# A change to a kernel

A Trainium2 kernel in raw Bass. Each change is traced through the code before it is run; then its result is given, and at the end why.

## The inputs

From the reference program:

~~~python
D_MODEL = 1024
BATCH = 1
SEQ = 2048
DEPTH = 1
DEC_BATCH = 8
DEC_SEQ = 8
PAST_LEN = 4096
PAGE_SIZE = 128
MIX_WIDTH = D_MODEL
ATT_HEADS = 8
ATT_KV_HEADS = 2
ATT_HEAD_DIM = 64
ATT_GROUP = ATT_HEADS // ATT_KV_HEADS
WINDOW = 128
ATT_BLOCK = WINDOW
ATT_SCALE = ATT_HEAD_DIM ** -0.5
ML_HEADS = 4
ML_V_DIM = 128
ML_QK_DIM = 64
ML_CHUNK = 64
ML_SCALE = ML_QK_DIM ** -0.5
D_FF = 2816
CONV_W = 3
EPS = 1e-6
ATT_Q_W = ATT_HEADS * ATT_HEAD_DIM
ATT_KV_W = ATT_KV_HEADS * ATT_HEAD_DIM
ML_QK_W = ML_HEADS * ML_QK_DIM
ML_V_W = ML_HEADS * ML_V_DIM
IN_WIDTH = ATT_Q_W + 2 * ATT_KV_W + 2 * ML_QK_W + 2 * ML_V_W + 2 * ML_HEADS
kernel_name = "hymba_swa_sink_mlstm_convffn_step"
_drawn_inputs = setup_inputs
def setup_inputs(seed: int = 0) -> dict:
    key = jax.random.key(seed)
    ks = jax.random.split(key, 24)
    f32 = jnp.float32
    nrm = lambda k, shape, s: jax.random.normal(k, shape, f32) * s
    b_gates = jnp.concatenate([
        nrm(ks[11], (DEPTH, ML_HEADS), 0.1),
        3.0 + nrm(ks[12], (DEPTH, ML_HEADS), 0.5)], axis=-1)
    return {
        "x_prompt": nrm(ks[0], (BATCH, SEQ, D_MODEL), 1.0),
        "x_sample": nrm(ks[1], (DEC_BATCH, DEC_SEQ, D_MODEL), 1.0),
        "cache_attn_k": nrm(ks[2], (DEPTH, DEC_BATCH, WINDOW, ATT_KV_HEADS, ATT_HEAD_DIM), 1.0),
        "cache_attn_v": nrm(ks[3], (DEPTH, DEC_BATCH, WINDOW, ATT_KV_HEADS, ATT_HEAD_DIM), 1.0),
        "state_mlstm_C": nrm(ks[4], (DEPTH, DEC_BATCH, ML_HEADS, ML_V_DIM, ML_QK_DIM), 0.1),
        "state_mlstm_n": nrm(ks[5], (DEPTH, DEC_BATCH, ML_HEADS, ML_QK_DIM), 0.1),
        "state_mlstm_m": nrm(ks[6], (DEPTH, DEC_BATCH, ML_HEADS), 1.0),
        "cache_ffn_conv": nrm(ks[7], (DEPTH, DEC_BATCH, CONV_W - 1, D_FF), 1.0),
        "norm_mix_w": 1.0 + nrm(ks[8], (DEPTH, D_MODEL), 0.02),
        "w_in": nrm(ks[9], (DEPTH, D_MODEL, IN_WIDTH), D_MODEL ** -0.5),
        "b_gates": b_gates,
        "q_norm_w": 1.0 + nrm(ks[13], (DEPTH, ATT_HEAD_DIM), 0.02),
        "k_norm_w": 1.0 + nrm(ks[14], (DEPTH, ATT_HEAD_DIM), 0.02),
        "sinks": nrm(ks[15], (DEPTH, ATT_HEADS), 0.5),
        "ml_norm_w": 1.0 + nrm(ks[16], (DEPTH, ML_V_W), 0.02),
        "w_out": nrm(ks[17], (DEPTH, MIX_WIDTH, D_MODEL), MIX_WIDTH ** -0.5),
        "norm_ffn_w": 1.0 + nrm(ks[18], (DEPTH, D_MODEL), 0.02),
        "w_ffn_in": nrm(ks[19], (DEPTH, D_MODEL, 2 * D_FF), D_MODEL ** -0.5),
        "conv_w": nrm(ks[20], (DEPTH, CONV_W, D_FF), CONV_W ** -0.5),
        "conv_b": nrm(ks[21], (DEPTH, D_FF), 0.02),
        "w_down": nrm(ks[22], (DEPTH, D_FF, D_MODEL), D_FF ** -0.5),
    }
def setup_inputs(seed=0):
    import zlib
    import numpy as np
    out = dict(_drawn_inputs(seed))
    spreads = {}
    factors = {'q_norm_w': 8.0,
     'k_norm_w': 2.9,
     'sinks': 64.0,
     'ml_norm_w': 6.984,
     'norm_ffn_w': 2.904,
     'conv_b': 5.636}
    for name, (base, spread) in spreads.items():
        noise = np.random.default_rng([zlib.crc32(name.encode()), seed]).standard_normal(out[name].shape)
        drawn = base * np.exp(spread * noise) if base else spread * noise
        out[name] = __import__('jax').numpy.asarray(drawn.astype(out[name].dtype))
    for name, factor in factors.items():
        out[name] = (out[name] * factor).astype(out[name].dtype)
    return out
~~~

## The kernel

This version passes the check below. Parts that the changes do not touch are left out, as marked.

~~~python
from contextlib import ExitStack
import concourse.bass as bass
from concourse import mybir
F32 = mybir.dt.float32
F32R = mybir.dt.float32r
ALU = mybir.AluOpType
ACT = mybir.ActivationFunctionType
AX = mybir.AxisListType.X
P = 128
D = 1024
KC = D // P
SEQ = 2048
NT = SEQ // P
SB, ST = 8, 8
NS = SB * ST
HQ, HKV, HD = 8, 2, 64
GQ = HQ // HKV
WIN = 128
MH, MQK, MV = 4, 64, 128
MVE = MV + 1
FF = 2816
FC = FF // P
CW = 3
# ... lines 24 to 27 left out
ATT_W = HQ * HD + 2 * HKV * HD
# ... lines 29 to 31 left out
MLQ = MH * MQK
MLV = MH * MV
ML_W = 2 * MLQ + 2 * MLV
GATES = 2 * MH
IN_W = ATT_W + ML_W + GATES
ML_G = 3
ML_GW = ML_W // ML_G
ML_SAMPLE_AT = 14
class Tile:
    def __init__(self, i, c):
        self.i, self.c, self.p = i, c, c % 2
    @property
    def n(self):
        return 2 * self.i + self.c
    @property
    def h(self):
        return self.i + self.c // 2
    def __add__(self, k):
        return Tile(self.i, self.c + k)
    def __sub__(self, k):
        return Tile(self.i, self.c - k)
def wait(eng, sem, value):
    if isinstance(value, int) and value <= 0:
        return
    eng.wait_ge(sem, value)
class Steps:
    def __init__(self, sem, per=1):
        self.sem, self.per = sem, per
    def mark(self, ins):
        ins.then_inc(self.sem, 1)
    def wait(self, eng, tile, step=None):
        step = self.per - 1 if step is None else step
        wait(eng, self.sem, self.per * tile.n + step + 1)
class Landed:
    def __init__(self, sems, per=1):
        self.sems, self.per = sems, per
    def mark(self, dma, tile):
        dma.then_inc(self.sems[tile.p], 16)
    def wait(self, eng, tile):
        wait(eng, self.sems[tile.p], 16 * self.per * (tile.h + 1))
def mm3(nc, out, a_hi, a_lo, b_hi, b_lo, first, last):
    nc.tensor.matmul(out, a_hi, b_hi, start=first, stop=False)
    nc.tensor.matmul(out, a_hi, b_lo, start=False, stop=False)
    return nc.tensor.matmul(out, a_lo, b_hi, start=False, stop=last)
# ... lines 76 to 85 stand in the diff
        at = (self.nc.sbuf_base + 31) // 32 * 32
        raw = self.sb(f"{name}_raw", shape)
        return raw, self.nc.alloc_sbuf_tensor_at(f"{self.tag}_{name}_lo", shape, F32R, offset=at)
    def sem(self, name):
        self.sems.append(self.nc.alloc_semaphore(name=f"{self.tag}_{name}"))
        return self.sems[-1]
    def steps(self, name, per=1):
        return Steps(self.sem(name), per)
    def landed(self, name, per=1):
        return Landed([self.sem(f"{name}0"), self.sem(f"{name}1")], per)
# ... lines 96 to 98 left out
class Weight:
    def __init__(self, keep, name, width, gates=0):
        self.width, self.main = width, width - gates
        at = (keep.nc.sbuf_base + 31) // 32 * 32
        self.offset = at
        raw = keep.sb(f"{name}_raw", [P, KC * width])
        self.raw = raw[:, :].rearrange("p (c n) -> p c n", c=KC)
        self.lo_buf = keep.nc.alloc_sbuf_tensor_at(f"{keep.tag}_{name}_lo", [P, KC * width], F32R, offset=at)
        self.lo = self.lo_buf[:, :].rearrange("p (c n) -> p c n", c=KC)
        self.landed = [keep.sem(f"{name}_landed{n}") for n in range(KC // 2)]
        self.gates_landed = keep.sem(f"{name}_gates_landed")
    def load(self, sp, src):
        for c in range(KC):
            sp.dma_start(self.raw[:, c, 0:self.main], src[c * P:(c + 1) * P, :]).then_inc(self.landed[c // 2], 16)
    def load_gates(self, sp, src):
        sp.dma_start(self.raw[:, :, self.main:self.width], src.rearrange("(c p) n -> p c n", p=P)).then_inc(self.gates_landed, 16)
    def use(self, k, name):
        self.hi_buf = k.sb(f"{name}_hi", [P, KC * self.width], F32R)
        self.hi = self.hi_buf[:, :].rearrange("p (c n) -> p c n", c=KC)
        self.sems(k, name)
    def use_over(self, k, offset):
# ... lines 120 to 122 left out
        self.sems(k, "next")
    def sems(self, k, name):
# ... lines 125 to 151 left out
class MlstmStart:
    POOL_CHUNKS, DVE_CHUNKS = (1, 4), (0, 2, 3, 5, 6, 7)
    def __init__(self, ahead, m_dram):
        self.w = Weight(ahead, "ml_w", ML_W)
        self.h_in = ahead.landed("ml_h_in")
        self.proj = ahead.steps("ml_proj", ML_G)
        self.z_ready = ahead.steps("ml_z_ready", ML_G)
        self.os = ahead.sb("os", [P, 4, HD])
        self.os_out = ahead.sem("os_out")
        self.gz = ahead.sb("gz", [P, 2, NT + 1, MH])
        self.m_dram = m_dram
    def use_over(self, k, w_offset, h_offset, x_offset):
        self.w.use_over(k, w_offset)
        self.h_offset, self.z_offset = h_offset, x_offset
        self.hh = k.nc.alloc_sbuf_tensor_at("att_next_hh", [P, 2, 2, D], F32R, offset=h_offset)
        self.z = k.nc.alloc_sbuf_tensor_at("att_next_z", [P, 2, ML_W], F32, offset=x_offset)
        self.cols_offset = x_offset + 2 * ML_W * 4
        self.cols = k.nc.alloc_sbuf_tensor_at("att_next_cols", [P, 5 * NT * MH], F32, offset=self.cols_offset)
        self.rows = k.nc.alloc_sbuf_tensor_at("att_next_rows", [P, 5 * P], F32, offset=self.cols_offset + 5 * NT * MH * 4)
    def load_h(self, sp, h_dram, t):
        self.h_in.mark(sp.dma_start(self.hh[:, t.p, :, :].bitcast(F32), h_dram[bass.ds(t.n, 1)].rearrange("a p b n -> (a p) b n")), t)
    def project_hi(self, nc, pe, bank, c):
        if c == 0:
            self.h_in.wait(pe, Tile(0, 0))
        pe.wait_ge(self.w.rounded, c + 1)
        at = slice(c * P, (c + 1) * P)
        for part in range(2):
            for g in range(ML_G):
                nc.tensor.matmul(bank[g][:, :], self.hh[:, 0, part, at], self.w.hi[:, c, g * ML_GW:(g + 1) * ML_GW],
                                 start=c == 0 and part == 0, stop=False)
    def project_lo(self, nc, pe, bank, c):
        at = slice(c * P, (c + 1) * P)
        if c in self.POOL_CHUNKS:
            pe.wait_ge(self.w.split_pool, self.POOL_CHUNKS.index(c) + 1)
        else:
            pe.wait_ge(self.w.split, self.DVE_CHUNKS.index(c) + 1)
        for g in range(ML_G):
            ins_ = nc.tensor.matmul(bank[g][:, :], self.hh[:, 0, 0, at], self.w.lo[:, c, g * ML_GW:(g + 1) * ML_GW],
                                    start=False, stop=c == KC - 1)
            if c == KC - 1:
                self.proj.mark(ins_)
    def keep_z(self, nc, act, bank, g):
        t = Tile(0, 0)
        self.proj.wait(act, t, g)
        self.z_ready.mark(nc.scalar.activation(self.z[:, 0, g * ML_GW:(g + 1) * ML_GW], bank[g][:, :], ACT.Copy))
def store_os(sp, o_dram, start):
# ... lines 198 to 205 left out
class Rooms:
    def __init__(self, nc, base):
        self.nc, self.base, self.end = nc, base, 0
# ... lines 209 to 215 left out
class OutStart:
    def __init__(self, nc, k, base):
        r = self.rooms = Rooms(nc, base)
        self.SET, self.T_SET = KC * 2 * P * 4, 3 * KH * P * 4
        self.A_BYTES = 7 * KH * HM * 4
        self.A_TAIL = self.A_BYTES - 7 * KH * GROUPS[0].H * 4
        self.at_b_hi0, self.at_t_hi0, self.at_small = r.room(self.SET), r.room(self.T_SET), r.room(832)
        self.at_w = r.room(2 * KC * D * 4 + 32)
        self.at_b1 = r.room(2 * self.SET + 2 * self.T_SET)
        self.at_a, self.at_a_hi = r.room(self.A_BYTES), r.room(self.A_BYTES)
        self.at_b0, self.at_t0 = r.room(self.SET), r.room(self.T_SET)
        chunks = lambda a: a[:, :].rearrange("p (c n) -> p c n", c=KC)
        self.w_raw, self.w_lo = (chunks(a) for a in r.twin("w", self.at_w, [P, KC * D]))
        self.w_hi = chunks(r.put("w_hi", self.at_w + KC * D * 4, [P, KC * D], F32R))
        self.o = r.put("o", self.at_a, [P, 2, D])
        self.x1 = r.put("x1", self.at_a_hi + self.A_BYTES - self.A_TAIL, [P, 2, D])
        self.norm_w = r.put("norm_w", self.at_b1, [P, D])
        self.o_hi = [r.put(f"o_hi{n}", self.at_b1 + (12 + 8 * n) * D, [P, D], F32R) for n in range(2)]
        self.o_lo = [r.put(f"o_lo{n}", self.at_b1 + (16 + 8 * n) * D, [P, D], F32R) for n in range(2)]
        self.w_landed = [k.sem(f"w_landed{n}") for n in range(KC // 2)]
        self.w_rounded, self.w_ready, self.norm_in = k.sem("w_rounded"), k.sem("w_ready"), k.sem("norm_in")
        self.o_in, self.x_in = k.landed("o_in"), k.landed("x_in")
        self.o_turned, self.o_rounded, self.o_split = k.steps("o_turned", 2), k.steps("o_rounded", 2), k.steps("o_split", 2)
        self.proj = k.steps("proj", 2)
        self.ml_o_out, self.state_out = k.landed("ml_o_out"), k.sem("state_out")
    def load_o(self, sp, p, o_dram):
        self.o_in.mark(sp.dma_start(self.o[0:p.rows, p.p, :], o_dram[p.row:p.row + p.rows, :]), p)
# ... lines 243 to 257 left out
    def turn_o(self, nc, pe, banks, ident):
        p = Position(0)
        self.o_in.wait(pe, p)
        for b in range(2):
            for c in range(4):
                ins_ = nc.tensor.transpose(banks[b][:, c * P:(c + 1) * P], self.o[:, 0, (b * 4 + c) * P:(b * 4 + c + 1) * P], ident[:, :])
# ... lines 264 to 284 left out
class Constants:
    def __init__(self, nc, C, ins, k):
        self.nc, self.C, self.ins = nc, C, ins
        self.built, self.landed, self.mix_in = k.sem("built"), k.sem("landed"), k.sem("mix_in")
        self.count = 0
    def load_mix(self, sp):
        sp.dma_start(self.C["norm_mix"][:, :], self.ins["norm_mix_w"][0:1, :].partition_broadcast(P)).then_inc(self.mix_in, 16)
    def load(self, sp):
        nc, C, ins, landed = self.nc, self.C, self.ins, self.landed
        for dst, src in (
            (C["q_norm"], ins["q_norm_w"][0:1, :].partition_broadcast(P)),
            (C["k_norm"], ins["k_norm_w"][0:1, :].partition_broadcast(P)),
            (C["ml_norm"], ins["ml_norm_w"][0:1, :].partition_broadcast(P)),
            (C["gate_bias"], ins["b_gates"][0:1, :].partition_broadcast(P)),
        ):
            sp.dma_start(dst[:, :], src).then_inc(landed, 16)
        for n in range(4):
            at = SLOT_HEAD[2 * n]
            sp.dma_start(C["sinks"][:, 2 * n:2 * n + 2], ins["sinks"][0:1, at:at + 2].partition_broadcast(P)).then_inc(landed, 16)
        with nc.allow_non_contiguous_dma(reason="a few gate biases and sinks"):
            sp.dma_start(C["sink_rows"][0:GQ, :], ins["sinks"][0, :].rearrange("(k j) -> j k", j=GQ)).then_inc(landed, 16)
        self.loads = 16 * 9
# ... lines 307 to 313 left out
    def build_first(self, pool):
        nc, C = self.nc, self.C
        self.done(nc.gpsimd.memset(C["ident"][:], 0.0))
        self.done(nc.gpsimd.memset(C["mhalf"][:], -0.5))
        self.select(pool, C["ident"][:, :], [[-1, P]], 0, 1, 1.0)
    FIRST = 3
    ALL = 26
    def build_rest(self, pool):
        nc, C = self.nc, self.C
# ... lines 323 to 337 left out
        self.select(pool, C["mask_s8"][:, :], [[-1, WIN + ST]], WIN, 1, NEG, op=ALU.is_ge)
        self.select(pool, C["blk"][:, :], [[-ST, SB]], 0, 1, 0.0, op=ALU.is_ge, in_=C["ones"][0:NS, 0:SB])
# ... lines 340 to 348 stand in the diff
        h_offset = (nc.sbuf_base + 31) // 32 * 32
        h_hi = k.sb("h_hi", [P, 2, D], F32R)
# ... lines 351 to 357 left out
        z = k.sb("z", [P, 2, ATT_W])
# ... lines 359 to 424 left out
        o_ready = k.steps("o_ready")
# ... lines 426 to 447 left out
        def h_bank(t, b):
# ... lines 449 to 455 stand in the diff
                x_normed.wait(sp, t - 2)
# ... lines 457 to 460 left out
            def store_h(t):
                h_split.wait(sp, t)
                cols = slice(0, D)
                if t.c == NT:
                    for part, src in ((0, h_hi), (1, h_lo)):
                        h_out.mark(sp.dma_start(h_dram[NT, :, part, :].rearrange("p (c r) -> p c r", c=KC)[:, :, 0:NS],
                                                src[:, t.p, :].bitcast(F32).rearrange("p (c r) -> p c r", c=KC)[:, :, 0:NS]), t)
                    return
                h_out.mark(sp.dma_start(h_dram[bass.ds(t.n, 1), :, 0, :].rearrange("a p n -> (a p) n"), h_hi[:, t.p, cols].bitcast(F32)), t)
                h_out.mark(sp.dma_start(h_dram[bass.ds(t.n, 1), :, 1, :].rearrange("a p n -> (a p) n"), h_lo[:, t.p, cols].bitcast(F32)), t)
            def store_o(t):
                o_ready.wait(sp, t)
                o_out.mark(sp.dma_start(o_dram[bass.ds(t.n * P, P), 0:QW], o[:, t.p, :]), t)
# ... lines 474 to 476 left out
            w.load(sp, ins["w_in"][0][:, 0:ATT_W])
            with nc.allow_non_contiguous_dma(reason="eight gate columns"):
                w.load_gates(sp, ins["w_in"][0][:, IN_W - GATES:IN_W])
            const.load(sp)
            def load_caches():
                sp.dma_start(ck[:, :, :], ins["cache_attn_k"][0].rearrange("b s k d -> s b (k d)")).then_inc(s_in, 16)
                sp.dma_start(cv[:, :, :], ins["cache_attn_v"][0].rearrange("b s k d -> s b (k d)")).then_inc(s_in, 16)
                for b_ in range(SB):
                    for cache, out in ((ins["cache_attn_k"], outs["k_sample"]), (ins["cache_attn_v"], outs["v_sample"])):
                        sp.dma_start(out[0, b_, 0:WIN - ST].rearrange("s k d -> s (k d)"),
                                     cache[0, b_, ST:WIN].rearrange("s k d -> s (k d)")).then_inc(s_out, 16)
            def period(t):
# ... lines 489 to 495 left out
                if static and t.c == 1:
                    load_ahead(sp)
# ... lines 498 to 503 left out
            start.load_h(sp, h_dram, Tile(0, 0))
            start.load_h(sp, h_dram, Tile(0, 1))
            z_ready.wait(sp, samp)
            for b_ in range(SB):
                sp.dma_start(vnew[:, b_, :], z[b_ * ST:(b_ + 1) * ST, samp.p, QW + KVW:ATT_W]).then_inc(s_vnew, 16)
            store_o(Tile(0, NT - 2))
            sp.wait_ge(g_dve, 15)
            sp.dma_start(start.m_dram.rearrange("t (h p) -> (t h) p", h=MH), g_neg).then_inc(g_out, 16)
            sp.dma_start(outs["m_prompt"][0], g_starts[:, GR:GR + MH]).then_inc(g_out, 16)
# ... lines 513 to 515 left out
            sp.dma_start(outs["v_prompt"][0, 0].rearrange("s k d -> s (k d)"), v[:, last.c % 3, :]).then_inc(v_out, 16)
            for b_ in range(SB):
                sp.dma_start(outs["v_sample"][0, b_, WIN - ST:WIN].rearrange("s k d -> s (k d)"),
                             z[b_ * ST:(b_ + 1) * ST, samp.p, QW + KVW:ATT_W]).then_inc(s_out, 16)
            qk_normed.wait(sp, samp)
            for b_ in range(SB):
                sp.dma_start(outs["k_sample"][0, b_, WIN - ST:WIN].rearrange("s k d -> s (k d)"),
# ... lines 523 to 531 left out
        @block.tensor
        def _(pe):
            def turn_h(t):
# ... lines 535 to 539 left out
                for b in range(2):
                    for c in range(4):
                        ins_ = nc.tensor.transpose(h_bank(t, b)[:, c * P:c * P + r],
                                                   hn[0:r, (b * 4 + c) * P:(b * 4 + c + 1) * P], C["ident"][0:r, 0:r])
# ... lines 544 to 563 left out
            def turn_p(t, first=False, banks=range(4)):
                s_exp.wait(pe, t, banks[0] // 2)
                for b in banks:
                    for hh in range(2):
                        h = 2 * b + hh
                        for part in ((1,) if first else (0, 1)):
                            at = hh * 256 + part * P
                            ins_ = nc.tensor.transpose(bank[4 + b][:, at:at + P],
                                                       s[:, h * 256 + part * P:h * 256 + (part + 1) * P], C["ident"][:, :])
# ... lines 573 to 577 left out
                    ins_ = nc.tensor.transpose(bank[2][:, j * P:j * P + r], qn[0:r, j * P:(j + 1) * P], C["ident"][0:r, 0:r])
                qk_turned.mark(ins_)
                qk_turned.mark(nc.tensor.transpose(bank[3][:, 0:r], kn[0:r, :], C["ident"][0:r, 0:r]))
# ... lines 581 to 634 left out
                ins_ = nc.tensor.transpose(bank[2][0:GR, n * P:(n + 1) * P], gz[:, n, 0:NT, :].rearrange("p t h -> p (t h)"), C["ident"][:, :])
# ... lines 636 to 642 left out
                    ins_ = nc.tensor.transpose(bank[b][:, c * P:(c + 1) * P], ck[:, b * 4 + c, :], C["ident"][:, :])
# ... lines 644 to 646 left out
            o_ready.wait(pe, last - 1)
            for j in range(GQ):
                ins_ = nc.tensor.transpose(bank[2][:, j * P:j * P + NS], qn[0:NS, j * P:(j + 1) * P], C["ident"][0:NS, 0:NS])
            qk_turned.mark(ins_)
            qk_turned.mark(nc.tensor.transpose(bank[3][:, 0:NS], kn_s[:, :], C["ident"][0:NS, 0:NS]))
# ... lines 652 to 672 left out
                ins_ = nc.tensor.transpose(bank[4][0:1, n * GR:(n + 1) * GR], src[:, P - 1:P], C["ident"][0:GR, 0:GR])
# ... lines 674 to 677 left out
            nc.tensor.transpose(bank[4][0:GR, 2 * GR:2 * GR + 1], g_starts[:, 0:GR], C["ident"][0:1, 0:1]).then_inc(g_pe, 1)
# ... lines 679 to 683 left out
                nc.tensor.transpose(bank[6][:, g * P:(g + 1) * P], ss[:, g, 0:WIN], C["ident"][:, :])
                ins_ = nc.tensor.transpose(bank[7][0:ST, g * P:(g + 1) * P], ss[:, g, WIN:WIN + ST], C["ident"][:, :])
# ... lines 686 to 691 left out
                nc.tensor.transpose(bank[5][:, n * GR:(n + 1) * GR], g_r[n], C["ident"][0:GR, 0:GR])
# ... lines 693 to 695 left out
            o_ready.wait(pe, last)
# ... lines 697 to 706 left out
        def _(act):
# ... lines 708 to 758 left out
            def period(t):
                static = isinstance(t.i, int)
                ahead = not (static and t.c + 2 > NT)
# ... lines 762 to 798 left out
        def _(dve):
# ... lines 800 to 908 left out
            def decays():
                dve.wait_ge(g_act, 3)
                nc.vector.tensor_scalar(g_diag, C["ident"][0:GR, 0:GR], g_r[1][:, P - 1:P], None, ALU.mult).then_inc(g_dve, 1)
# ... lines 912 to 934 left out
            def period(t):
                static = isinstance(t.i, int)
                ahead = not (static and t.c + 2 > NT)
                if ahead:
                    var_x(t + 2)
                if ahead:
# ... lines 941 to 945 left out
                if ahead:
# ... lines 947 to 1000 left out
        @block.gpsimd
        def _(pool):
            def rstd_x(t):
                r = rows(t)
                x_var.wait(pool, t)
                x_rstd.mark(nc.gpsimd.tensor_tensor(xr[0:r, :], xvar[0:r, :], C["mhalf"][0:r, 0:1], ALU.pow))
            def keep_v(t):
                r = rows(t)
                v_kept.mark(nc.gpsimd.tensor_tensor(v[0:r, t.c % 3, :], z[0:r, t.p, QW + KVW:ATT_W], C["ones"][0:r, 0:KVW], ALU.mult))
# ... lines 1010 to 1014 left out
            def rstd_z(t):
                r = rows(t)
                z_var.wait(pool, t)
                z_rstd.mark(nc.gpsimd.tensor_tensor(qr[0:r, :], qvar[0:r, :], C["mhalf"][0:r, :], ALU.pow))
# ... lines 1019 to 1037 left out
            def period(t):
# ... lines 1039 to 1044 left out
                if static and t.c == NT - 1:
                    qk_turned.wait(pool, t)
                    pool.dma_start(outs["k_prompt"][0, 0].rearrange("s k d -> s (k d)"), kn[:, :]).then_inc(k_out, 16)
# ... lines 1048 to 1059 stand in the diff
        k.sb("w_rest", [P, (start.h_offset - w.hi_offset) // 4 - KC * w.width])
        assert (nc.sbuf_base + 31) // 32 * 32 == start.h_offset
        k.sb("hh", [P, 2, 2, D], F32R)
        assert (nc.sbuf_base + 31) // 32 * 32 == start.z_offset
        k.sb("z", [P, 2, ML_W])
# ... lines 1065 to 1078 left out
        CT = k.sb("CT", [P, 2, MVE])
# ... lines 1080 to 1107 left out
        h_done = k.steps("h_done")
# ... lines 1109 to 1115 left out
        o_ready = k.steps("o_ready")
        o_out = first.ml_o_out
        state_zero = k.sem("state_zero")
        prompt_turned, prompt_kept = k.sem("prompt_turned"), k.sem("prompt_kept")
# ... lines 1120 to 1144 left out
        R = k.sb("rows", [MH, 4, NS])
# ... lines 1146 to 1157 left out
        Cp = k.sb("Cp", [P, 2 * P])
# ... lines 1159 to 1162 left out
            ins_.then_inc(ev[name], 1)
        DELTA = (6, 4, 2, 3)
# ... lines 1165 to 1171 stand in the diff
                if n >= 2:
                    capped.wait(sp, Tile(0, n - 2))
                sp.dma_start(neg_m[:, n % 2, :], start.m_dram[n:n + 1, :].partition_broadcast(P)).then_inc(m_in[n % 2], 16)
            def load_h(t):
                proj.wait(sp, t - 2)
                dst = hh[:, t.p, :, :].bitcast(F32)
                if is_sample(t):
                    cut = lambda x_: x_.rearrange("p a (c r) -> p (a c) r", r=P)[:, :, 0:NS]
                    h_in.mark(sp.dma_start(cut(dst), cut(h_dram[NT])), t)
                else:
                    n = token_tile(t)
                    h_in.mark(sp.dma_start(dst, h_dram[n:n + 1].rearrange("a p b n -> (a p) b n")), t)
            def store_o(t):
                o_ready.wait(sp, t)
                r, at = rows(t), token_tile(t) * P
                o_out.mark(sp.dma_start(o_dram[at:at + r, QW:QW + MLV], o[0:r, t.p, :]), t)
# ... lines 1188 to 1193 left out
            store_os(sp, o_dram, start)
            def store_sample_state():
                sp.wait_ge(ev["mscan"], SB)
                with nc.allow_non_contiguous_dma(reason="32 stabilisers"):
                    sp.dma_start(outs["m_sample"][0].rearrange("b h -> h b"),
                                 m_s[:, :].rearrange("h (b t) -> h b t", t=ST)[:, :, ST - 1]).then_inc(ev["out"], 16)
                sp.wait_ge(ev["nn"], 2)
                sp.dma_start(outs["n_sample"][0].rearrange("b h d -> b (h d)"), nn[:, :]).then_inc(ev["out"], 16)
                for hd in range(MH):
                    sp.wait_ge(ev["Cn"], hd + 1)
                    sp.dma_start(outs["C_sample"][0, :, hd].rearrange("b v d -> v b d"), Cn[:, hd]).then_inc(ev["out"], 16)
            def load_out_start():
# ... lines 1206 to 1208 left out
                first.load_o(sp, Position(0), o_dram)
                first.load_w(sp, ins)
                first.load_o(sp, Position(1), o_dram)
# ... lines 1212 to 1230 left out
        @block.tensor
        def _(pe):
# ... lines 1233 to 1243 left out
            def turn(t):
                r = rows(t)
                state.wait(pe, t - 1)
                for n in range(4):
                    ins_ = nc.tensor.transpose(bank[2][:, n * P:n * P + r], z[0:r, t.p, QM + n * P:QM + (n + 1) * P], C["ident"][0:r, 0:r])
                turned.mark(ins_)
            def scores(t):
# ... lines 1251 to 1256 left out
                for j in range(2):
                    for n in range(2):
                        part, at = slice(n * MQK, (n + 1) * MQK), slice(j * P, (j + 1) * P)
                        ins_ = nc.tensor.matmul(bank[(4, 7)[n]][:, j * MVE:(j + 1) * MVE], q_T[part, at], CT[part, j, :], start=True, stop=True)
# ... lines 1261 to 1272 left out
            def turn_gates():
                inter_kept.wait(pe, samp - 1)
                for n in range(2):
                    ins_ = nc.tensor.transpose(bank[4][0:MH, n * NS:(n + 1) * NS], gz[0:NS, n, NT, :], C["ident"][0:NS, 0:NS])
                sig(ins_, "gates_turned")
            def turn_states(q):
                for n in range(4):
                    b_, j = (4 * q + n) // 2, (4 * q + n) % 2
                    ins_ = nc.tensor.transpose(bank[5 + q % 2][:, n * P:(n + 1) * P],
                                               C0[:, b_ * MH + 2 * j:b_ * MH + 2 * j + 2, :].rearrange("v h d -> v (h d)"), C["ident"][:, :])
                sig(ins_, "C0_turned")
            def turn_normalisers():
                for j in range(2):
                    ins_ = nc.tensor.transpose(bank[7][:, j * SB:(j + 1) * SB], n0[:, j * P:(j + 1) * P], C["ident"][0:SB, 0:SB])
# ... lines 1287 to 1302 left out
                    nc.tensor.transpose(bank[7][0:NS, n * MH:(n + 1) * MH], R[:, n, :], C["ident"][0:MH, 0:MH])
# ... lines 1304 to 1306 left out
                sig(nc.tensor.transpose(bank[7][0:SB, 16 + MH * SB:16 + MH * SB + MH], sc, C["ident"][0:MH, 0:MH]), "spread")
# ... lines 1308 to 1332 left out
                    ins_ = nc.tensor.transpose(bank[5][0:NS, hd * P:(hd + 1) * P], iT[:, hd, :], C["ident"][:, :])
# ... lines 1334 to 1345 left out
                    ins_ = nc.tensor.transpose(bank[4][:, j * P:(j + 1) * P], CT[:, j, 0:MV], C["ident"][:, :])
# ... lines 1347 to 1393 left out
        def _(act):
# ... lines 1395 to 1418 left out
            def keep_inter(t):
                inter.wait(act, t)
                h_done.wait(act, t - 1)
# ... lines 1422 to 1445 left out
            def keep_num_s():
                h_done.wait(act, samp - 1)
# ... lines 1448 to 1493 left out
            nc.scalar.activation(Cp[:, :], bank[4][:, 0:2 * P], ACT.Copy).then_inc(prompt_kept, 1)
        @block.vector
        def _(dve):
# ... lines 1497 to 1542 left out
            def gate_out(t):
                r = rows(t)
                o_exp.wait(dve, t)
                o_ready.wait(dve, t - 1)
# ... lines 1547 to 1717 left out
        @block.gpsimd
        def _(pool):
# ... lines 1720 to 1733 left out
            def square_h(t):
                r = rows(t)
                o_ready.wait(pool, t - 1)
                h_done.wait(pool, t)
                h_square.mark(nc.gpsimd.tensor_tensor(hq[0:r, :], h[0:r, :], h[0:r, :], ALU.mult))
            def rstd_h(t):
# ... lines 1740 to 1742 left out
                h_rstd.mark(nc.gpsimd.tensor_tensor(hr[0:r, :], hvar[0:r, :], C["mhalf"][0:r, 0:MH], ALU.pow))
# ... lines 1744 to 1747 left out
            def period(t):
                keep_v(t)
                weigh_k(t)
                square_h(t)
                rstd_h(t)
# ... lines 1753 to 1759 stand in the diff
    def __add__(self, k):
        return Position(self.c + k)
# ... lines 1762 to 1784 left out
class Group:
    def __init__(self, index, base, prompt, samples, item):
        self.index, self.base, self.pn, self.sample = index, base, prompt, samples > 0
        self.TG = prompt + samples
        self.H = self.TG // 2
        self.ntile = (self.TG + P - 1) // P
        self.items = [(j, g) for j in range(self.ntile) for g in range(2)]
        self.NI = len(self.items)
        self.item = item
        self.ahead = 6 if self.sample else 4
# ... lines 1795 to 1798 left out
NP = FC // 2
# ... lines 1800 to 1806 left out
B11, B21, B22, T1, T2, T3, T4 = range(7)
PRODUCTS = ((A11, B11, 0), (S2, T2, 1), (A12, B21, 0), (S3, T3, 1), (S1, T1, 2), (A22, T4, 1), (S4, B22, 2))
# ... lines 1809 to 1815 stand in the diff
    TG = max(G.TG for G in groups)
    ntile = max(G.ntile for G in groups)
    HEAD = CW - 1
# ... lines 1819 to 1826 left out
    conv_rows = put("conv_rows", at_a_hi, [SB * (CW - 1) + CW + 1, FF])
# ... lines 1828 to 1850 left out
    conv_s = acc[:, ntile - 1, 0:FC * NSC]
    rows_s = acc[:, ntile - 1, FC * NSC:FC * NSC + 3 * P]
    rows_p = b_raw[1][0:FC * HEAD, 0:P]
# ... lines 1854 to 1899 left out
    s_dram = h2_dram[:, 1].rearrange("p c n -> p (c n)")
# ... lines 1901 to 1954 left out
    def kept_parts(p, b):
# ... lines 1956 to 1959 left out
        for half in range(2):
            lo, hi = max(at_, half * G.H), min(end_, (half + 1) * G.H)
            if lo < hi:
# ... lines 1963 to 1969 stand in the diff
            o_turned.wait(sp, p - 2)
            first.load_o(sp, p, o_dram)
# ... lines 1972 to 1974 left out
        def store_x1(p):
            x_normed.wait(sp, p)
            x1_out.mark(sp.dma_start(x1_dram[p.tile, 0:p.rows, :], x1[0:p.rows, p.p, :]), p)
        def store_h(p):
            h_kept.wait(sp, p)
            n = slice(KH * p.paired, KC)
            sp.dma_start(h2_dram[:, 0, n, p.row:p.row + P], h_of(p)[:, :].rearrange("p (c r) -> p c r", r=P)[:, n, :]).then_inc(h_out, 16)
# ... lines 1982 to 1987 left out
        def store_y(G, j):
            w_added(sp, (G, NP - 1), 2 * j + 1)
            if G.tile(j) == NT:
                sp.dma_start(outs["y_sample"].rearrange("b t d -> (b t) d"), acc[0:NS, j, :]).then_inc(y_out[j], 16)
            else:
                sp.dma_start(outs["y_prompt"][0, G.base + j * P:G.base + (j + 1) * P, :], acc[:, j, :]).then_inc(y_out[j], 16)
        def load_acc(G, j):
# ... lines 1995 to 1997 left out
            sp.dma_start(acc[0:r, j, :], x1_dram[G.tile(j), 0:r, :]).then_inc(acc_in[j], 16)
# ... lines 1999 to 2014 left out
        def load_next_a(G):
            last = (groups[G.index - 1], NP - 1)
            free = (6, 9, 10, 12, 13, 13, 13) if G.index == 1 else range(7, 14)
            for slot in A_ORDER:
                w_prod(sp, last, free[slot])
                if slot in (A11, A12, A22):
                    part, col = slot != A11, G.base + G.H * (slot == A22)
                    src = h2_dram[:, 0, part * KH:(part + 1) * KH, col:col + G.H]
# ... lines 2023 to 2025 left out
        def store_conv_s():
            sp.wait_ge(rows_kept, 2)
            dst = outs["conv_sample"][0].rearrange("b c (f k) -> f (b c) k", k=P)
            for q in range(3):
# ... lines 2030 to 2036 stand in the diff
                with nc.allow_non_contiguous_dma(reason="a normaliser of 64"):
# ... lines 2038 to 2045 stand in the diff
        for p in positions:
            if p.c >= 1:
                store_x1(p - 1)
                if 2 <= p.c + 1 <= LAST_AT:
# ... lines 2050 to 2055 stand in the diff
                load_b(0, 0)
            if p is final:
# ... lines 2058 to 2101 left out
        sp.dma_start(outs["conv_prompt"][0, 0].rearrange("c (f k) -> f c k", k=P), rows_p).then_inc(rows_out, 16)
# ... lines 2103 to 2107 left out
    @block.tensor
    def _(pe):
        def turn_o(p):
            o_in.wait(pe, p)
            for b in range(2):
                o_split.wait(pe, p - 1, b)
                for c in range(4):
                    ins_ = nc.tensor.transpose(bank[2 + b][:, c * P:c * P + p.rows],
                                               o[0:p.rows, p.p, (b * 4 + c) * P:(b * 4 + c + 1) * P], ident[0:p.rows, 0:p.rows])
                o_turned.mark(ins_)
        def turn_h(p):
            x_normed.wait(pe, p)
            for b in range(2):
                h_kept.wait(pe, p - 1, b)
                for c in range(4):
                    ins_ = nc.tensor.transpose(bank[4 + b][:, c * P:c * P + p.rows],
                                               hn[0:p.rows, (b * 4 + c) * P:(b * 4 + c + 1) * P], ident[0:p.rows, 0:p.rows])
# ... lines 2125 to 2133 left out
        def turn_rows():
            pe.wait_ge(rows_in, 48)
            n = SB * (CW - 1) + CW + 1
            for f in range(FC):
                ins_ = nc.tensor.transpose(bank[6][:, f * n:(f + 1) * n], conv_rows[:, f * P:(f + 1) * P], ident[0:n, 0:n])
# ... lines 2139 to 2197 left out
        def turn_conv_p():
            w_tail(pe, LAST, 0)
            pe.wait_ge(rows_kept, 2)
            nc.tensor.transpose(bank[3][0:FC * HEAD, 0:P], halo[:, :], ident[:, :]).then_inc(rows_turned, 1)
# ... lines 2202 to 2227 left out
    def _(act):
# ... lines 2229 to 2305 left out
        def keep_conv_s():
            act.wait_ge(rows_turned, 1)
            nc.scalar.activation(rows_s[:, 0:2 * P], bank[3][:, 0:2 * P], ACT.Copy).then_inc(rows_kept, 1)
            n = FC * NSC - 2 * P
            nc.scalar.activation(rows_s[0:n, 2 * P:3 * P], bank[3][0:n, 2 * P:3 * P], ACT.Copy).then_inc(rows_kept, 1)
        def keep_conv_p():
            act.wait_ge(rows_turned, 2)
            nc.scalar.activation(rows_p, bank[3][0:FC * HEAD, 0:P], ACT.Copy).then_inc(rows_kept, 1)
# ... lines 2314 to 2354 left out
                round_d(r, 1)
        for p in positions:
# ... lines 2357 to 2362 stand in the diff
            if p is final:
                w_s_made(act, final.pair - 1, 3)
# ... lines 2365 to 2385 left out
    @block.vector
    def _(dve):
# ... lines 2388 to 2525 left out
        for p in positions:
            add_x(p, 0)
            if p.c == 3:
                dve.wait_ge(rows_laid, 1)
                nc.vector.tensor_copy(conv_cols[:, :], bank[6][:, 0:FC * CC]).then_inc(cols_laid, 1)
# ... lines 2531 to 2549 left out
        for q in range(3):
            for n in range(max(G.ahead, 4 * q), 4 * q + 4):
# ... lines 2552 to 2556 left out
    @block.gpsimd
    def _(pool):
        def rstd_x(p):
            x_normed.wait(pool, p - 1)
            x_var.wait(pool, p)
            x_rstd.mark(nc.gpsimd.tensor_tensor(xr[0:p.rows, :], xvar[0:p.rows, :], mhalf[0:p.rows, 0:1], ALU.pow))
# ... lines 2563 to 2604 left out
        def heads(r):
            G, i = r
            w_made(pool, before(r), 1)
            nc.gpsimd.tensor_copy(cc[:, :, :], conv_cols[:, 2 * i * CC:2 * (i + 1) * CC].rearrange("p (x c) -> p x c", x=2)).then_inc(cols_kept, 1)
            if G.index == 0:
                ins_ = nc.gpsimd.memset(gp[:, :, 0:HEAD], 0.0)
            else:
                ins_ = nc.gpsimd.tensor_copy(gp[:, :, 0:HEAD], halo[:, 2 * i * HEAD:2 * (i + 1) * HEAD].rearrange("p (x c) -> p x c", x=2))
# ... lines 2613 to 2616 left out
        def tails(r):
# ... lines 2618 to 2625 left out
            nc.gpsimd.tensor_copy(halo[:, 2 * i * HEAD:2 * (i + 1) * HEAD].rearrange("p (x c) -> p x c", x=2),
# ... lines 2627 to 2655 left out
def constant_buffers(nc, ctx):
    def sb(name, shape):
        return ctx.enter_context(nc.sbuf_tensor(name, shape, F32))
    names = {
        "mask": [P, 4 * P], "cap": [P, P], "cap64": [NS, NS], "sel_head": [MH, MH * P], "sel_t": [ST, P],
        "sel_j": [GQ, P], "mask_s8": [ST, WIN + ST], "blk": [NS, SB], "ones": [P, P],
        "norm_mix": [P, D], "ml_norm": [P, MLV], "q_norm": [P, HD], "k_norm": [P, HD],
# ... lines 2663 to 2668 stand in the diff
        def kept(name, shape):
            return outer.enter_context(nc.sbuf_tensor(name, shape, F32))
# ... lines 2671 to 2698 stand in the diff
_OUTS = [("y_prompt", (1, SEQ, D)), ("y_sample", (SB, ST, D)),
         ("k_prompt", (1, 1, WIN, HKV, HD)), ("v_prompt", (1, 1, WIN, HKV, HD)),
         ("C_prompt", (1, 1, MH, MV, MQK)), ("n_prompt", (1, 1, MH, MQK)), ("m_prompt", (1, 1, MH)),
         ("conv_prompt", (1, 1, CW - 1, FF)),
         ("k_sample", (1, SB, WIN, HKV, HD)), ("v_sample", (1, SB, WIN, HKV, HD)),
         ("C_sample", (1, SB, MH, MV, MQK)), ("n_sample", (1, SB, MH, MQK)), ("m_sample", (1, SB, MH)),
         ("conv_sample", (1, SB, CW - 1, FF))]
def kernel(**inputs):
# ... lines 2707 to 2712 left out
    for name in _INS:
        a = _np.ascontiguousarray(inputs[name])
        arrays[f"in_{name}_dram"] = a
        args.append(nc.dram_tensor(f"in_{name}_dram", a.shape, _mybir.dt.from_np(a.dtype), kind="ExternalInput").ap())
    for name, shape in _OUTS:
        results.append(nc.dram_tensor(f"out_{name}_dram", shape, F32, kind="ExternalOutput").ap())
    h_dram = nc.dram_tensor("h_parts", (NT + 1, P, 2, D), F32, kind="Internal").ap()
    o_dram = nc.dram_tensor("mixed", (SEQ + NS, D), F32, kind="Internal").ap()
    x1_dram = nc.dram_tensor("x1", (NT + 1, P, D), F32, kind="Internal").ap()
    h2_dram = nc.dram_tensor("h2_parts", (P, 2, KC, SEQ + NS), F32, kind="Internal").ap()
    trunk_step(nc, dict(zip(_INS, args)), {n: r for (n, _), r in zip(_OUTS, results)}, h_dram, o_dram, x1_dram, h2_dram)
    r = _run(nc, [arrays], core_ids=[0])
    return tuple(r.results[0][f"out_{name}_dram"] for name, _ in _OUTS)
~~~

## The check

Each version is built for the chip and then run in the instruction-level simulator with its race detector on. The run must end, and the outputs must be finite and agree with the reference within bounds. A version can fail by a data race, a semaphore race, a deadlock, NaN or inf, wrong values, a read of memory that it has not written, or a refusal by the build. The simulator fills memory that was never written with NaN and refuses most reads of bytes that still belong to an earlier tile. The race detector takes semaphore waits and drains, with what follows from them, as order. Queue order serves between TensorE's matmuls and transposes, except in the row-tile case below; on another engine it does not order a compute instruction's write after an earlier compute instruction's read, whatever the distance. It also counts as data races, when nothing orders them, two engines on one PSUM bank and 32-partition quadrant, reads included; two matmuls from different row tiles of one tiling mode into one bank and quadrant; and two Pool instructions in which different Q7 cores both read or both write the same 16 partitions, the cores being counted from each operand's start partition. A wait on an engine's compute instruction covers its earlier compute instructions. Most reads of SBUF or PSUM bytes last written under another tensor's name are refused, padding included.

## Change 1, to the kernel above

~~~diff
--- before.py
+++ after.py
@@ -76,10 +76,6 @@
 class Stage:
     def __init__(self, nc, ctx, tag):
         self.nc, self.ctx, self.tag, self.sems = nc, ctx, tag, []
-        ctx.callback(self.clear)
-    def clear(self):
-        self.nc.clear_and_free_semaphores(self.sems)
-        self.nc.all_engine_barrier()
     def sb(self, name, shape, dt=F32):
         return self.ctx.enter_context(self.nc.sbuf_tensor(f"{self.tag}_{name}", shape, dt))
     def twin(self, name, shape):
@@ -340,9 +336,9 @@
         self.select(pool, C["blk"][:, :], [[ST, SB]], ST - 1, -1, 0.0, op=ALU.is_ge)
         assert self.count == self.ALL
         pool.wait_ge(self.built, self.ALL)
-def attention(nc, C, bank, ins, outs, h_dram, o_dram, w, start, load_ahead):
+def attention(nc, block, k, C, bank, ins, outs, h_dram, o_dram, w, start, load_ahead):
     with ExitStack() as ctx:
-        k = Stage(nc, ctx, "att")
+        k.ctx = ctx
         const = Constants(nc, C, ins, k)
         next_w = start.w
         w.use(k, "w")
@@ -449,7 +445,6 @@
             if b == 0:
                 return bank[2]
             return bank[4] if isinstance(t.i, int) and t.i == 0 and t.c == 1 else bank[0]
-        block = ctx.enter_context(nc.Block())
         @block.sync
         def _(sp):
             def load_x(t):
@@ -1048,12 +1043,12 @@
                 weigh_qk(t + 1)
             tiles_each(period, 0, NT)
             next_w.subtract_pool(nc, pool, start.POOL_CHUNKS)
-def mlstm(nc, C, bank, ins, outs, h_dram, o_dram, start, first):
+def mlstm(nc, block, k, C, bank, ins, outs, h_dram, o_dram, start, first):
     QM, KM, VM, OM = 0, MLQ, 2 * MLQ, 2 * MLQ + MLV
     G, GW = ML_G, ML_GW
     slot = [(h % 2) * 2 + h // 2 for h in range(MH)]
     with ExitStack() as ctx:
-        k = Stage(nc, ctx, "ml")
+        k.ctx = ctx
         w = start.w
         assert (nc.sbuf_base + 31) // 32 * 32 == w.hi_offset
         k.sb("w_hi", [P, KC * w.width])
@@ -1165,7 +1160,6 @@
         def nq_of(hd):
             bk, at = ((7, 64), (4, 2 * P))[hd % 2]
             return bank[bk][0:NS, at + (hd // 2) * SB:at + (hd // 2 + 1) * SB]
-        block = ctx.enter_context(nc.Block())
         @block.sync
         def _(sp):
             def load_m(n):
@@ -1753,7 +1747,10 @@
                 weigh_h(t)
             pool.wait_ge(state_zero, 1)
             tiles_each(period, 0, NT + 1)
-        return Cp, CT
+        return MlstmEnd(Cp, CT, prompt_kept, h_done, o_ready)
+class MlstmEnd:
+    def __init__(self, Cp, CT, prompt_kept, h_done, o_ready):
+        self.Cp, self.CT, self.prompt_kept, self.h_done, self.o_ready = Cp, CT, prompt_kept, h_done, o_ready
 class Position(Tile):
     def __init__(self, n):
         super().__init__(0, n)
@@ -1809,7 +1806,7 @@
 PIECE_OF = (0, 1, 0, 2, 3, 2, 3)
 A_ORDER = (A11, S2, A12, S3, S1, A22, S4)
 A_SUMS = ((S1, S3, A22, ALU.add), (S2, S1, A11, ALU.subtract), (S3, A11, S3, ALU.subtract), (S4, A12, S2, ALU.subtract))
-def late(nc, k, ctx, first, bank, ident, mhalf, ins, outs, o_dram, x1_dram, h2_dram, conv_cols, halo, prompt_state):
+def late(nc, block, k, first, bank, ident, mhalf, ins, outs, o_dram, x1_dram, h2_dram, conv_cols, halo, ml_end):
     CC = SB * (CW - 1) + CW + 1
     NSC = SB * (CW - 1)
     groups = GROUPS
@@ -1963,7 +1960,6 @@
                 slot = ((A11, A12), (S3, A22))[half][b]
                 parts.append((A_raw(slot, G)[:, :, lo - half * G.H:hi - half * G.H], lo - at_, hi - at_))
         return parts
-    block = ctx.enter_context(nc.Block())
     @block.sync
     def _(sp):
         def load_o(p):
@@ -2030,7 +2026,8 @@
                 n = min(8, FC - 8 * q)
                 sp.dma_start(dst[8 * q:8 * q + n], rows_s[0:n * NSC, q * P:(q + 1) * P]).then_inc(rows_out, 16)
         load_o(positions[2])
-        Cp, CT = prompt_state
+        Cp, CT = ml_end.Cp, ml_end.CT
+        sp.wait_ge(ml_end.prompt_kept, 1)
         for j in range(2):
             for hd in range(2):
                 sp.dma_start(outs["C_prompt"][0, 0, 2 * j + hd], Cp[:, j * P + hd * MQK:j * P + (hd + 1) * MQK]).then_inc(first.state_out, 16)
@@ -2038,8 +2035,7 @@
                     sp.dma_start(outs["n_prompt"][0, 0, 2 * j + hd, :].rearrange("(d a) -> d a", a=1),
                                  CT[hd * MQK:(hd + 1) * MQK, j, MV:MVE]).then_inc(first.state_out, 16)
         sp.wait_ge(first.state_out, 16 * 8)
-        first.ml_o_out.wait(sp, Tile(0, NT))
-        first.ml_o_out.wait(sp, Tile(0, NT - 1))
+        ml_end.o_ready.wait(sp, Tile(0, NT))
         sp.dma_start(conv_rows[0:SB * (CW - 1), :], ins["cache_ffn_conv"][0].rearrange("b c f -> (b c) f")).then_inc(rows_in, 16)
         sp.dma_start(conv_rows[SB * (CW - 1):SB * (CW - 1) + CW, :], ins["conv_w"][0]).then_inc(rows_in, 16)
         sp.dma_start(conv_rows[SB * (CW - 1) + CW:SB * (CW - 1) + CW + 1, :], ins["conv_b"][0:1, :]).then_inc(rows_in, 16)
@@ -2050,6 +2046,9 @@
                     load_x(p + 1)
                 if (p - 2).paired:
                     store_s(p - 2)
+            if p.c == 3:
+                first.ml_o_out.wait(sp, Tile(0, NT))
+                first.ml_o_out.wait(sp, Tile(0, NT - 1))
             if 1 <= p.c <= LAST_AT - 2:
                 load_o(p + 2)
             if p.c == SAMPLE_AT + 1:
@@ -2357,6 +2356,8 @@
             if p is not final:
                 round_o(p + 1)
             if p.c == 1:
+                ml_end.h_done.wait(act, Tile(0, NT))
+            if p.c == 6:
                 act.wait_ge(first.state_out, 16 * 8)
                 first.ml_o_out.wait(act, Tile(0, NT))
                 first.ml_o_out.wait(act, Tile(0, NT - 1))
@@ -2663,6 +2664,9 @@
         "sinks": [P, HQ], "gate_bias": [P, GATES], "sink_rows": [GQ, HKV],
     }
     return {n: sb(n, shape) for n, shape in names.items()}
+def end_stages(nc, stages):
+    nc.clear_and_free_semaphores([sem for stage in stages for sem in stage.sems])
+    nc.all_engine_barrier()
 def trunk_step(nc, ins, outs, h_dram, o_dram, x1_dram, h2_dram):
     rows = SB * (CW - 1)
     with ExitStack() as outer:
@@ -2671,28 +2675,34 @@
         ident = kept("ident", [P, P])
         mhalf = kept("mhalf", [P, HQ + HKV])
         bank = [outer.enter_context(nc.psum_tensor(f"bank{b}", [P, 512], F32)) for b in range(8)]
-        late_stage = Stage(nc, outer, "late")
+        stages = [Stage(nc, outer, tag) for tag in ("ahead", "first", "att", "ml", "late")]
+        ahead, att_start, att_stage, ml_stage, late_stage = stages
         sizes = [4 * FC * (rows + CW + 1), 4 * FC * (CW - 1), 0]
         base = nc.sbuf_base
         for size in sizes:
             base = (base + 31) // 32 * 32 + size
         first = OutStart(nc, late_stage, base)
-        with ExitStack() as inner:
-            C = constant_buffers(nc, inner)
-            C["ident"], C["mhalf"] = ident, mhalf
-            ahead = Stage(nc, inner, "ahead")
-            m_dram = nc.dram_tensor("gate_rows", (NT, MH * P), F32, kind="Internal").ap()
-            start = MlstmStart(ahead, m_dram)
-            w_in = ins["w_in"][0]
-            def load_ml_w(sp):
-                start.w.load(sp, w_in[:, ATT_W:ATT_W + ML_W])
-            with ExitStack() as first_ctx:
-                att_w = Weight(Stage(nc, first_ctx, "first"), "att_w", ATT_W + GATES, GATES)
-                attention(nc, C, bank, ins, outs, h_dram, o_dram, att_w, start, load_ml_w)
-            prompt_state = mlstm(nc, C, bank, ins, outs, h_dram, o_dram, start, first)
-        conv_cols = kept("conv_cols", [P, FC * (rows + CW + 1)])
-        halo = kept("halo", [P, FC * (CW - 1)])
-        late(nc, late_stage, outer, first, bank, ident, mhalf, ins, outs, o_dram, x1_dram, h2_dram, conv_cols, halo, prompt_state)
+        inner = outer.enter_context(ExitStack())
+        C = constant_buffers(nc, inner)
+        C["ident"], C["mhalf"] = ident, mhalf
+        ahead.ctx = inner
+        m_dram = nc.dram_tensor("gate_rows", (NT, MH * P), F32, kind="Internal").ap()
+        start = MlstmStart(ahead, m_dram)
+        w_in = ins["w_in"][0]
+        def load_ml_w(sp):
+            start.w.load(sp, w_in[:, ATT_W:ATT_W + ML_W])
+        with ExitStack() as first_ctx, nc.Block() as block:
+            att_start.ctx = first_ctx
+            att_w = Weight(att_start, "att_w", ATT_W + GATES, GATES)
+            attention(nc, block, att_stage, C, bank, ins, outs, h_dram, o_dram, att_w, start, load_ml_w)
+        end_stages(nc, (att_start, att_stage))
+        with nc.Block() as block:
+            ml_end = mlstm(nc, block, ml_stage, C, bank, ins, outs, h_dram, o_dram, start, first)
+            inner.close()
+            conv_cols = kept("conv_cols", [P, FC * (rows + CW + 1)])
+            halo = kept("halo", [P, FC * (CW - 1)])
+            late(nc, block, late_stage, first, bank, ident, mhalf, ins, outs, o_dram, x1_dram, h2_dram, conv_cols, halo, ml_end)
+        end_stages(nc, (ahead, ml_stage, late_stage))
 _INS = ["x_prompt", "x_sample", "cache_attn_k", "cache_attn_v", "state_mlstm_C", "state_mlstm_n", "state_mlstm_m",
         "cache_ffn_conv", "norm_mix_w", "w_in", "b_gates", "q_norm_w", "k_norm_w", "sinks", "ml_norm_w", "w_out",
         "norm_ffn_w", "w_ffn_in", "conv_w", "conv_b", "w_down"]
~~~

### Trace

1. The hunks in order.
- `Stage` loses its callback `clear`: no clear or barrier on stack exit.
- `attention` and `mlstm` take `block` and `k`, set `k.ctx = ctx`, and drop their own `nc.Block()`.
- `mlstm` returns `MlstmEnd` with `Cp`, `CT`, `prompt_kept`, `h_done`, `o_ready`.
- `late` takes `block` and `ml_end`, and loses `ctx`.
- Late SP: new wait `prompt_kept >= 1`; the two `ml_o_out` waits before `conv_rows` become `o_ready.wait(Tile(0, NT))`; the `ml_o_out` pair moves to `p.c == 3`.
- Late ACT: at `p.c == 1` a wait on `h_done`; the `state_out` and `ml_o_out` waits move to `p.c == 6`.
- `end_stages` is new. `trunk_step` uses one block for attention and one block for `mlstm` plus `late`, with `inner.close()` between the two calls.

2. Are semaphores cleared while something still waits on them? `end_stages(nc, (att_start, att_stage))` stands after the first `with` closes, so after the block. The final call clears `ahead`, `ml_stage` and `late_stage` after the second block. `ml_end.h_done`, `o_ready` and `prompt_kept` belong to `ml_stage`, so they hold their counts through `late`. `OutStart` semaphores were already carried across. Each stage appears once in the two calls, so none is cleared twice or missed. Nothing wrong there.

3. Does the semaphore pool run out? `late`'s own semaphores now coexist with those of `ahead` and `ml`. The chip has 256 for each core. The allocations are largely left out, so the total cannot be formed. The attention stages are freed first, which limits the growth.

4. Is the SBUF stack consistent? `mlstm` closes its own `ctx` on return. `inner.close()` then pops the constants and the ahead buffers, and `conv_cols` and `halo` take the start of `C`. Sizes: 4*22*20 = 1760 bytes and 4*22*2 = 176, as in `sizes = [4 * FC * (rows + CW + 1), 4 * FC * (CW - 1), 0]` (rows = 16). These begin at the same base as before, since `inner` was opened after `first` was made. `ident` and `mhalf` are `kept`, outside. Addresses are unchanged, so what changes is only order.

5. Which bytes do `conv_cols` and `halo` cover? `mask` is the first constant, 4*128*4 = 2048 bytes, and 1936 bytes lie inside it. The visible writes are DVE's `tensor_copy(conv_cols...)` at `p.c == 3` and the Pool's halo copy in `tails`. The mask fits attention, and attention is still closed off by its block, the clear and the barrier. No printed `mlstm` line reads `mask`. The copy into `conv_cols` also waits `rows_laid`, which comes from PE's `turn_rows`, itself behind `rows_in >= 48`, behind SP's `o_ready` wait for tile 16. That chain places the write after the last `o_ready` as well.

6. SP reads `Cp` and `CT` early. Without the barrier, what orders the ACT write of `Cp`? `nc.scalar.activation(Cp[:, :], bank[4]...).then_inc(prompt_kept, 1)` meets the new `sp.wait_ge(ml_end.prompt_kept, 1)`. For `CT`, PE transposed `CT[:, j, 0:MV]` into bank 4 before ACT could copy it, so the last state write precedes through PE. The normaliser column `MV:MVE` belongs to the same state update as far as the printed lines show. Both reads are ordered.

7. Does `load_o` read `o_dram` rows that have not landed? `load_o(positions[2])` is issued first, then `load_o(3)` at p.c = 1 and `load_o(4)` at p.c = 2, all before the moved `ml_o_out` waits. Their rows are token tiles 2 and 3 and the sample's tile, which is stored at index 14. The ml `o` buffer has two slots by parity, so the producer of tile 16 must have waited for the store of tile 14; SP meets `o_ready` of tile 16 in `store_o(NT)` before the late part. Stores through index 14 are thereby landed, if the producer's wait on `o_out` is there; its line is left out. The stores still open are indices 15 and 16, which are token tiles 14 and 15 because the sample stands at 14. The wait at `p.c == 3` precedes `load_o(5)`, so it precedes those tiles. The first trips, the middle and the end hold.

8. Is `conv_rows` written over the ml `o` buffer while stores 15 and 16 still read it? `conv_rows` is 11264 bytes at `at_a_hi`. The ml `o` address is left out, so overlap cannot be shown. The wait was narrowed to `o_ready`, which orders the Pool's and DVE's last accesses but not the DMA reads. The later ACT wait at 6, kept on `ml_o_out`, points to `o`, `Cp` and `CT` lying in a region ACT reaches later. The printed lines show no overlap.

9. What does ACT write before `p.c == 6`? At p.c = 0 it does `round_o(1)`, into `o_hi[1]` at `at_b1 + 20*1024`. It needs PE's `o_turned` of position 1, and PE is then past all ml matmuls. From p.c = 1 it is past `h_done` of tile 16, so past DVE's accesses up to there. `round_o(2)` at p.c = 1 precedes that wait, but it reuses `o_hi[0]`, which `OutStart` already filled under ml. Nothing new is touched by it.

10. PSUM without a barrier: bank 4 is read by ACT for `Cp`, and late `turn_h(0)` writes bank 4, with `h_kept.wait(pe, p - 1, b)` skipped at zero. The Trainium skill's PSUM page makes two engines on one bank and quadrant an error. `turn_h(0)` waits `x_normed(0)`, which needs the projection of position 0. If a projection of position 1, or any ACT step of `late`, comes before it on PE, the wait covers ACT's last ml instruction. PE's loop and the place of `round_o(0)` are left out, so this stays the thinnest place. `turn_o(1)` on banks 2 and 3 comes after PE's wait on `state` of the last tile, so the earlier occupants are gone.

11. DVE and Pool get no new wait. DVE's first late write is `add_x(0)`, behind PE's projection. Could the Pool still be in `weigh_h` of tile 16? Its operands are `h1`, `hq` and `ml_norm`; `x1` and `o` of `first` were already live during ml, so they cannot share bytes with these. The address of `hn` is left out. Also, the 832-byte room at base + 16 KiB lies over old `ml_w` data that PE finished with before any late projection. The Pool's own write of `xr` waits `x_var`. No conflict shows.

12. Deadlock check: every new wait names an ml increment issued by an engine whose ml part needs nothing from `late`. ACT's wait on `state_out >= 128` needs eight DMAs, 4 `Cp` and 4 `CT`, issued by SP before its loop. SP's earlier `load_o(2)` needs only `o_turned(0)`. No cycle.

13. Weighing: no printed line shows a certain fault. The riskiest new access is late PE's write of bank 4 against ACT's copy to `Cp`, closed through ACT's in-order completion behind PE's waits. For the SBUF and DMA side, `prompt_kept`, `o_ready` and `h_done` close the visible accesses. The forecast is a pass, with a data race as the main alternative.

Verdict before the run: it passes the check (chance of passing: 66 in 100).

### Result

The version passed the check. It also gave the right result on a Trainium2 chip.

## Why change 1 passed

A near version failed with a data race:

~~~text
RaceCondition: Single-core race (core 0)
READ(ml_Cp) without proper synchronization with prior op WRITE(ml_Cp) which is Activation instruction #519, but this READ is only synchronized with Activation instructions through #518. The current op is SDMA packets on HWDGE queue of SP (qSPDynamicHW) engines 0,1,2,3,4,5,6,7,8,9,10,11,12,13,14,15 (#244 on engine 0).
Prior Instruction I-6581 : ACT Activation wait:S[ml_prompt_turned]>=1 out=[dt.float32@ml_Cp_set:[[256, 128], [1, 256]]] in=[dt.float32@bank4_set:[[512, 128], [1, 256]], 0, 1, 0] func=ActivationFunctionType.Copy  update:S[ml_prompt_kept]++1
[cut]
~~~

From that version to this one (the hunks that bear on the fault; 5 others are left out):

~~~diff
--- before.py
+++ after.py
@@ -1748,5 +1748,8 @@
             pool.wait_ge(state_zero, 1)
             tiles_each(period, 0, NT + 1)
-        return Cp, CT
+        return MlstmEnd(Cp, CT, prompt_kept, h_done, o_ready)
+class MlstmEnd:
+    def __init__(self, Cp, CT, prompt_kept, h_done, o_ready):
+        self.Cp, self.CT, self.prompt_kept, self.h_done, self.o_ready = Cp, CT, prompt_kept, h_done, o_ready
 class Position(Tile):
     def __init__(self, n):
@@ -2024,5 +2027,6 @@
                 sp.dma_start(dst[8 * q:8 * q + n], rows_s[0:n * NSC, q * P:(q + 1) * P]).then_inc(rows_out, 16)
         load_o(positions[2])
-        Cp, CT = prompt_state
+        Cp, CT = ml_end.Cp, ml_end.CT
+        sp.wait_ge(ml_end.prompt_kept, 1)
         for j in range(2):
             for hd in range(2):
~~~

The change puts `mlstm` and `late` in one `nc.Block()`. In the kernel before it, the end of `mlstm`'s own block, with the stage's clear and barrier, separated the ACT write of `Cp` from SP's stores of it. Inside one block that separation is gone, and here a semaphore wait takes its place.

The write is `nc.scalar.activation(Cp[:, :], bank[4][:, 0:2 * P], ACT.Copy).then_inc(prompt_kept, 1)`. The line that keeps the read right is `sp.wait_ge(ml_end.prompt_kept, 1)`, ahead of the `C_prompt` DMAs. `MlstmEnd` carries the semaphore out, and its clear comes only in the last `end_stages`.

The near version has the merged block but passes only `Cp, CT`. Its message names exactly this pair: a READ of `ml_Cp` on SP's HWDGE queue, synchronized with Activation instructions through #518, while the write is #519 and updates `ml_prompt_kept`, on which SP did not wait.

The deciding rule comes from the check and the message: semaphore waits and what follows from them give order. The DMA page agrees that any wait for a DMA is made on the issuing sequencer. The new `o_ready` and `h_done` waits go through `MlstmEnd`, which the near version lacks; where its `ml_o_out` waits stand is not printed. No run isolates any of these.

The trace in hindsight. The forecast was right. Step 6 decided it: it pairs the ACT increment of `prompt_kept` with SP's new wait, the pair in the near version's message.

Step 11 is false: "the 832-byte room at base + 16 KiB". `SET` is 8192 bytes and `T_SET` is 6144 with `KH` = 4, so the room starts at base + 14336. The other recounted numbers hold: 1760, 176, 1936, 11264 and 128.

Steps 5, 7, 8, 9, 10 and 11 rest partly on left-out lines: `rows_laid`, the wait on `o_out`, ml `o`'s address, the first `round_o`, PE's late loop and `hn`'s address. The pass settles in the simulator that none of these accesses races, bank 4 included, and the chip's result was right. Step 13 ranked bank 4 as riskiest, above the `Cp` read.

To carry over. When two stages that a block end and a barrier kept apart are merged into one block, list each buffer the later stage reads or overwrites, and find what orders that access after the last writer and, for an overwrite, after the last readers, DMA reads included.
